# A change to a kernel

A Trainium2 kernel in raw Bass. Each change is traced through the code before it is run; then its result is given, and at the end why.

## The inputs

From the reference program:

~~~python
D_MODEL = 1024
BATCH = 1
SEQ = 1024
DEPTH = 1
N_META = 16
EPS = 1e-6
ATT_HEADS = 8
Q_LORA = 384
KV_LORA = 256
QK_NOPE = 128
QK_ROPE = 64
V_HEAD = 128
ROPE_THETA = 10000.0
ATT_WIDTH = ATT_HEADS * V_HEAD
Q_BLOCK = 128
SSM_HEADS = 16
SSM_HEAD_DIM = 64
SSM_WIDTH = SSM_HEADS * SSM_HEAD_DIM
SSM_GROUPS = 2
SSM_HEADS_PER_GROUP = SSM_HEADS // SSM_GROUPS
SSM_STATE = 128
CONV_K = 4
CHUNK = 128
CONV_DIM = SSM_WIDTH + 2 * SSM_GROUPS * SSM_STATE
MIX_WIDTH = ATT_WIDTH + SSM_WIDTH
D_FF = 4 * D_MODEL
IN_SPLITS = (Q_LORA, KV_LORA, QK_ROPE, SSM_WIDTH, CONV_DIM, SSM_HEADS)
IN_WIDTH = sum(IN_SPLITS)
IN_OFFSETS = tuple(int(v) for v in np.cumsum(IN_SPLITS)[:-1])
kernel_name = "hymba_mla_ssd_sandwich_layer"
_drawn_inputs = setup_inputs
def setup_inputs(seed: int = 0) -> dict:
    key = jax.random.key(seed)
    ks = jax.random.split(key, 24)
    f32 = jnp.float32
    def nrm(k, shape, fan_in):
        return jax.random.normal(k, shape, f32) * (fan_in ** -0.5)
    def gain(k, shape):
        return 1.0 + 0.05 * jax.random.normal(k, shape, f32)
    dt0 = jnp.exp(jax.random.uniform(ks[10], (DEPTH, SSM_HEADS), f32) * (jnp.log(0.1) - jnp.log(0.001)) + jnp.log(0.001))
    return {
        "x": jax.random.normal(ks[0], (BATCH, SEQ, D_MODEL), f32),
        "meta_tokens": jax.random.normal(ks[1], (N_META, D_MODEL), f32),
        "norm_mix_pre": gain(ks[2], (DEPTH, D_MODEL)),
        "w_in": nrm(ks[3], (DEPTH, D_MODEL, IN_WIDTH), D_MODEL),
        "q_a_norm": gain(ks[4], (DEPTH, Q_LORA)),
        "w_q_up": nrm(ks[5], (DEPTH, Q_LORA, ATT_HEADS * (QK_NOPE + QK_ROPE)), Q_LORA),
        "kv_a_norm": gain(ks[6], (DEPTH, KV_LORA)),
        "w_kv_up": nrm(ks[7], (DEPTH, KV_LORA, ATT_HEADS * (QK_NOPE + V_HEAD)), KV_LORA),
        "conv_w": nrm(ks[8], (DEPTH, CONV_K, CONV_DIM), CONV_K),
        "conv_b": 0.01 * jax.random.normal(ks[9], (DEPTH, CONV_DIM), f32),
        "dt_bias": dt0 + jnp.log(-jnp.expm1(-dt0)),
        "a_log": jnp.log(jax.random.uniform(ks[11], (DEPTH, SSM_HEADS), f32, 1.0, 16.0)),
        "d_skip": gain(ks[12], (DEPTH, SSM_HEADS)),
        "ssm_norm": gain(ks[13], (DEPTH, SSM_WIDTH)),
        "w_out": nrm(ks[14], (DEPTH, MIX_WIDTH, D_MODEL), MIX_WIDTH),
        "norm_mix_post": gain(ks[15], (DEPTH, D_MODEL)),
        "norm_mlp_pre": gain(ks[16], (DEPTH, D_MODEL)),
        "w_mlp_up": nrm(ks[17], (DEPTH, D_MODEL, D_FF), D_MODEL),
        "w_mlp_down": nrm(ks[18], (DEPTH, D_FF, D_MODEL), D_FF),
        "norm_mlp_post": gain(ks[19], (DEPTH, D_MODEL)),
    }
def setup_inputs(seed=0):
    import zlib
    import numpy as np
    out = dict(_drawn_inputs(seed))
    spreads = {}
    factors = {'q_a_norm': 8.0, 'kv_a_norm': 8.0, 'conv_b': 39.329, 'd_skip': 8.0, 'ssm_norm': 8.0}
    for name, (base, spread) in spreads.items():
        noise = np.random.default_rng([zlib.crc32(name.encode()), seed]).standard_normal(out[name].shape)
        drawn = base * np.exp(spread * noise) if base else spread * noise
        out[name] = __import__('jax').numpy.asarray(drawn.astype(out[name].dtype))
    for name, factor in factors.items():
        out[name] = (out[name] * factor).astype(out[name].dtype)
    return out
~~~

## The kernel

This version passes the check below. Parts that the changes do not touch are left out, as marked.

~~~python
import numpy as np
import concourse.bass as bass
from concourse import mybir
F32 = mybir.dt.float32
F32R = mybir.dt.float32r
BF16 = mybir.dt.bfloat16
ALU = mybir.AluOpType
ACT = mybir.ActivationFunctionType
AX = mybir.AxisListType
P = 128
D = 1024
SEQ = 1024
META = 16
POS = SEQ + META
KD = D // P
NT = SEQ // P
QL, KVL, ROPE, NOPE, VH = 384, 256, 64, 128, 128
HEADS = 8
# ... lines 19 to 21 left out
OFF_KV, OFF_KR, OFF_Z, OFF_X, OFF_DT = QL, QL + KVL, QL + KVL + ROPE, QL + KVL + ROPE + SSMW, QL + KVL + ROPE + SSMW + CONVW
SCALE = float((NOPE + ROPE) ** -0.5)
# ... lines 24 to 60 left out
def setup(nc, io):
    k = K()
    k.nc, k.io, k.sem, m = nc, io, Sems(nc), Map(nc)
# ... lines 64 to 83 left out
    k.ps = nc.alloc_psum_tensor("ps", [P, 8, 512], F32)
    dr = lambda n, s, dt: nc.dram_tensor(n, s, dt, kind="Internal").ap()
    k.d_x = dr("d_x", (SEQ, SSMW), F32)
    k.d_xm = dr("d_xm", (META, SSMW), F32)
# ... lines 88 to 95 left out
    k.d_bm = pair("d_bm", (META, GROUPS * STATE))
    k.d_qr = pair("d_qr", (HEADS * ROPE, SEQ))
# ... lines 98 to 104 left out
def by_tile(a, kk, t0=0, n=NT):
# ... lines 106 to 111 left out
def cut_block(pool, k, fam, n, width, turn=0, by_stages=0, at=None):
    pool.wait_ge(k.sem(f"{fam}_landed{n % STAGES}"), 16 * (n // STAGES + 1) + by_stages)
    src = k.stage[:, n % STAGES, 0:width]
    slot = n % RING if at is None else at
    hi, lo = k.whi[:, slot, 0:width], k.wlo[:, slot, 0:width]
    pool.tensor_tensor(hi, src, k.zero[:, 0:1].broadcast_to([P, width]), ALU.add).then_inc(k.sem(fam + "_hi"), 1)
    pool.wait_ge(k.sem(fam + "_hi"), n + 1 + turn)
    pool.tensor_tensor(lo, src, hi.bitcast(F32), ALU.subtract).then_inc(k.sem(fam + "_cut"), 1)
def cut_hi(act, k, fam, n, at=None):
    act.wait_ge(k.sem(f"{fam}_landed{n % STAGES}"), 16 * (n // STAGES + 1))
    slot = n % RING if at is None else at
    act.activation(k.whi[:, slot, :], k.stage[:, n % STAGES, :], ACT.Copy).then_inc(k.sem(fam + "_hi"), 1)
def cut_lo(dve, k, fam, n, at=None):
    slot = n % RING if at is None else at
# ... lines 126 to 132 left out
def pair_weights(sp, k, i):
    for u in range(2):
        src = k.io["w_kv_up"][0].rearrange("(k p) (g u c) -> u g p k c", p=P, g=HEADS // 2, u=2)[u]
        sp.dma_start(k.wv_f[:, :, u, :], src[i][:, :, NOPE:NOPE + VH]).then_inc(k.sem("a_v_in"), 16)
def cut_head(pool, k, h, used=None):
    for n, (src, dst, name) in enumerate(((k.wq_f, k.wq, "a_q_in"), (k.wk_f, k.wk, "a_k_in"))):
# ... lines 139 to 141 left out
        a, hi, lo = (x[:, :, :].rearrange("p a b -> p (a b)") for x in (src, *dst))
# ... lines 143 to 145 left out
def cut_pair(pool, k, i):
    pool.wait_ge(k.sem("a_v_in"), 32 * i + 32)
    a, hi, lo = (x[:, :, :, :].rearrange("p a u b -> p (a u b)") for x in (k.wv_f, *k.wv))
# ... lines 149 to 151 left out
def phase_norm(k):
    nc, sem, m, ps, io = k.nc, k.sem, k.map, k.ps, k.io
# ... lines 154 to 169 left out
    cols = [(OFF_X, 512), (OFF_X + 512, 512), (OFF_X + 1024, 512), (0, QL), (OFF_KV, KVL + ROPE), (OFF_Z, 512), (OFF_Z + 512, 512)]
    k.blocks = [win[P * kk:P * kk + P, c:c + w] for c, w in cols for kk in range(KD)]
    qr_view = wqu.rearrange("k (h c) -> k h c", h=HEADS)[:, :, NOPE:NOPE + ROPE]
# ... lines 173 to 179 left out
    with nc.Block() as block:
# ... lines 181 to 294 left out
        def _(pe):
            def turn(n):
                half, kk = n // KD, n % KD
                pe.wait_ge(sem("xn"), 2 * half + 2)
                pe.wait_ge(sem("xa"), 2 * half + 2)
                if n >= 4:
                    pe.wait_ge(sem("t_lo"), n - 3)
                for i in range(4):
                    mm = pe.transpose(ps[:, BANK[n % 4], P * i:P * i + P], xt[:, 4 * half + i, P * kk:P * kk + P], k.ident[:, :])
                mm.then_inc(sem("turned"), 1)
# ... lines 305 to 317 left out
            for n in range(4):
                turn(n)
# ... lines 320 to 323 left out
            turn(4)
            turn(5)
            for n in range(6, 2 * KD):
                turn(n)
# ... lines 328 to 354 left out
def phase_project(k):
    nc, sem, m, ps, io, hT = k.nc, k.sem, k.map, k.ps, k.io, k.hT
# ... lines 357 to 367 left out
    zs, o = m.at("zs", [P, 4, 512], F32, o)
    o_top = o
    bt = []
    for s in ("hi", "lo"):
        t, o = m.at("btok" + s, [P, NT + 1, P], F32R, o)
        bt.append(t)
    oc = k.o_work
    cqs, oc = m.at("cqs", [P, NT, QL], F32, oc)
    cks, oc = m.at("cks", [P, NT + 1, KVL + ROPE], F32, oc)
# ... lines 377 to 396 left out
    k.dend, od = m.at("dend", T9, F32, od)
# ... lines 398 to 402 left out
    rope, o = m.at("rope", [P, NT + 1, ROPE], F32, o)
# ... lines 404 to 409 left out
    k.cqT, k.ckT, k.qrT = [], [], []
    for lst, name, shape in ((k.cqT, "cqT", [P, QL // P, SEQ]), (k.ckT, "ckT", [P, KVL // P, POS])):
# ... lines 412 to 416 left out
    k.wq, k.wk, k.wv = [], [], []
# ... lines 418 to 429 left out
    for s in ("hi", "lo"):
        t, ow = m.at("wv" + s, [P, KVL // P, 2, VH], F32R, ow)
        k.wv.append(t)
    k.wv_f, ow = m.at("wv_f", [P, KVL // P, 2, VH], F32, ow)
    assert ow <= o_rope
    mt, oh = m.at("mtmp2", [P, 3, META], F32, oh)
    qro, oh = m.at("qro", [P, 2, HEADS, ROPE], F32, oh)
# ... lines 437 to 446 left out
    def chunk_used(eng, c):
        if c < 3:
            eng.wait_ge(sem("x_done"), 4 * c + 4)
        elif c == 3:
            eng.wait_ge(sem("cq_done"), NT)
        elif c == 4:
            eng.wait_ge(sem("ck_done"), NT + 1)
        else:
            eng.wait_ge(sem("z_done"), NT * (c - 4))
    def rotate_half(eng, t, half, a, b):
        eng.wait_ge(sem("qr_raw"), t + 1)
# ... lines 458 to 464 stand in the diff
        step, done = sem(f"qro_step{half}"), sem(f"qro_done{half}")
        a3, b3 = (s[:, 0:256].rearrange("p (t c) -> p t c", c=32) for s in (a, b))
        if t:
            eng.wait_ge(done, t)
        if t >= 2:
            eng.wait_ge(sem("qr_turned"), t - 1)
        eng.tensor_tensor(a3, x[half], cos, ALU.mult).then_inc(step, 1)
        eng.tensor_tensor(b3, x[1 - half], sin, ALU.mult).then_inc(step, 1)
        eng.wait_ge(step, 2 * t + 2)
        eng.tensor_tensor(qro[:, t % 2, :, 32 * half:32 * half + 32], a3, b3, ALU.add if half else ALU.subtract).then_inc(done, 1)
    with nc.Block() as block:
        @block.sync
        def _(sp):
# ... lines 478 to 496 left out
            for f in range(NX):
# ... lines 498 to 504 left out
                if 0 <= q < KD:
                    sent = sem(f"xt_sent{q % 2}")
                    sp.dma_start(k.d_x[:, P * q:P * q + P].rearrange("(t p) n -> p t n", p=P), xt[:, q % 2, 0:NT, :]).then_inc(sent, 16)
                    sp.dma_start(k.d_xm[:, P * q:P * q + P], xt[0:META, q % 2, NT, :]).then_inc(sent, 16)
                elif 0 <= q < NXT:
                    for i in range(2):
                        sp.dma_start(k.d_bm[i][:, P * (q - KD):P * (q - KD) + P], bt[i][0:META, NT, :].bitcast(F32)).then_inc(sem("btm_sent"), 16)
                g = f - 1 - KD
                if 0 <= g < GROUPS:
                    sp.wait_ge(sem("xt0_out"), f)
                    sp.wait_ge(sem("xt1_out"), f)
                    for i in range(2):
                        sp.dma_start(k.d_b[i][:, P * g:P * g + P].rearrange("(t p) n -> p t n", p=P),
                                     bt[i][:, 0:NT, :].bitcast(F32)).then_inc(sem("bt_sent"), 16)
# ... lines 519 to 526 left out
            for g in range(2 * NT):
# ... lines 528 to 530 left out
                sp.dma_start(by_tile(k.d_zT, 4 * c + j, 4 * half, 4), zs[:, g % 4, :].rearrange("p (t n) -> p t n", n=P)).then_inc(sem(f"z_sent{g % 4}"), 16)
# ... lines 532 to 561 left out
        def _(pe):
# ... lines 563 to 612 left out
            for t in range(NT + 1):
# ... lines 614 to 618 left out
                w = KVL + ROPE + SH
# ... lines 620 to 656 left out
            for n in range(13):
                bank = 4 + n % 4
                if n >= 4:
                    pe.wait_ge(sem("lat_lo"), n - 3)
                if n < 6:
                    pe.wait_ge(sem("cq_scaled"), NT)
                elif n < 10:
                    pe.wait_ge(sem("ck_scaled"), NT + 1)
                else:
                    pe.wait_ge(sem("kro_done"), 3)
                half = n % 2
                if n < 12:
                    for i in range(4):
# ... lines 670 to 672 left out
                        elif n < 10:
# ... lines 674 to 683 left out
            def turn_qr(t):
                for half in range(2):
                    pe.wait_ge(sem(f"qro_done{half}"), t + 1)
                if t < 2:
                    pe.wait_ge(sem("lat_lo"), 13)
                else:
                    pe.wait_ge(sem("qrT_lo"), t - 1)
# ... lines 691 to 702 stand in the diff
                    for a, b in PASSES:
# ... lines 704 to 712 stand in the diff
                act.wait_ge(sem("x_turned"), 3 * f + part + 1)
                src = ps[:, 6, :].rearrange("p (a b) -> p a b", b=P) if part == 0 else ps[0:META, 6, 0:P]
                if f < KD:
                    if part == 0 and f >= 2:
                        act.wait_ge(sem(f"xt_sent{f % 2}"), 32 * (f // 2))
                    dst = xt[:, f % 2, 0:4, :] if part == 0 else xt[0:META, f % 2, NT, :]
                    act.activation(dst, src, ACT.Copy).then_inc(sem(f"xt{part}_out"), 1)
                else:
                    if f > KD:
                        act.wait_ge(sem("btm_sent" if part == 2 else "bt_sent"), 32 * (f - KD))
                    dst = bt[0][:, 0:4, :] if part == 0 else bt[0][0:META, NT, :]
                    act.activation(dst, src, ACT.Copy).then_inc(sem("bt_hi"), 1)
                    if part == 0:
                        act.wait_ge(sem("x_turned"), 3 * f + 2)
                        act.activation(bt[0][:, 4:8, :], ps[:, 7, :].rearrange("p (a b) -> p a b", b=P), ACT.Copy).then_inc(sem("bt_hi"), 1)
# ... lines 728 to 769 left out
            for g in range(2 * NT):
# ... lines 771 to 780 left out
                if g == 14:
                    act.wait_ge(sem("p_diff"), 3)
                    act.activation(flat9(k.dend), flat9(pa), ACT.Exp).then_inc(sem("p_exp"), 1)
# ... lines 784 to 787 left out
                act.activation(zs[:, g % 4, :], ps[:, g % 4, :], ACT.Silu).then_inc(sem("zs_done"), 1)
            for n in range(13):
# ... lines 790 to 794 left out
                elif n < 10:
                    kk = (n - 6) // 2
                    act.activation(k.ckT[0][:, kk, META + c0:META + c0 + 512], src, ACT.Copy, scale=col(k, "kva", kk)).then_inc(sem("lat_hi"), 1)
                elif n < 12:
                    act.activation(k.krT[:, META + c0:META + c0 + 512], src, ACT.Copy).then_inc(sem("lat_hi"), 1)
                else:
                    act.wait_ge(sem("lat_mt"), 2)
                    act.activation(k.ckT[0][:, :, 0:META], mt[:, 0:2, :], ACT.Copy).then_inc(sem("lat_hi"), 1)
                    act.activation(k.krT[:, 0:META], mt[:, 2, :], ACT.Copy).then_inc(sem("lat_hi"), 1)
            def raw_qr(t):
                act.wait_ge(sem("qr_done"), t + 1)
# ... lines 806 to 810 left out
                act.activation(zs[:, t % 4, :], ps[:, t % 4, :], ACT.Copy).then_inc(sem("qr_raw"), 1)
# ... lines 812 to 821 left out
        def _(dve):
            dve.memset(pre[:, :, 0:4], 0.0).then_inc(sem("pad_set"), 1)
            dve.memset(ss[:, :], 1.0).then_inc(sem("stat_set"), 1)
            def out_x(f, parts):
# ... lines 826 to 830 left out
                for part in parts:
# ... lines 832 to 837 left out
                    if part < 2:
                        src = ps[:, 6 + part, :].rearrange("p (a b) -> p a b", b=P)
                        hi, lo = (x[:, 4 * part:4 * part + 4, :] for x in bt)
                    else:
                        src = ps[0:META, 6, 0:P]
                        hi, lo = (x[0:META, NT, :] for x in bt)
# ... lines 844 to 878 left out
            wd = [w[:, 0:KD, KVL + ROPE:KVL + ROPE + SH] for w in W]
# ... lines 880 to 895 left out
            for t in range(NT + 1):
                rows = P if t < NT else META
                dve.wait_ge(sem("ck_done"), t + 1)
                dve.tensor_copy(cks[0:rows, t, :], ps[0:rows, t % 4, 0:KVL + ROPE]).then_inc(sem("ck_raw"), 1)
                dve.tensor_copy(k.dt[0:rows, t, :], ps[0:rows, t % 4, KVL + ROPE:KVL + ROPE + SH]).then_inc(sem("ck_out"), 1)
# ... lines 901 to 954 left out
            dve.wait_ge(sem("kro_done"), 2)
            dve.tensor_copy(kro[:, :, ROPE:P], kro[:, :, 0:ROPE]).then_inc(sem("kro_done"), 1)
            tables(dve)
            for n in range(13):
                c0 = 512 * (n % 2)
                src = ps[:, 4 + n % 4, :]
                if n == 12:
# ... lines 962 to 967 left out
                    dve.tensor_tensor(k.ckT[1][:, :, 0:META], mt[:, 0:2, :], k.ckT[0][:, :, 0:META].bitcast(F32), ALU.subtract).then_inc(sem("lat_m"), 1)
                    low = k.krT[ROPE:P, 0:META]
                    dve.tensor_tensor(low, mt[ROPE:P, 2, :], low.bitcast(F32), ALU.subtract).then_inc(sem("lat_lo"), 1)
# ... lines 971 to 975 left out
                elif n < 10:
                    kk = (n - 6) // 2
                    hi, lo = (x[:, kk, META + c0:META + c0 + 512] for x in k.ckT)
                    w = col(k, "kva", kk)
                else:
                    hi = lo = k.krT[ROPE:P, META + c0:META + c0 + 512]
                    src, w = ps[ROPE:P, 4 + n % 4, :], 1.0
                dve.scalar_tensor_tensor(lo, src, w, hi.bitcast(F32), ALU.mult, ALU.subtract).then_inc(sem("lat_lo"), 1)
            def low_qr(t):
                dve.wait_ge(sem("qrT_hi"), t + 1)
                if t >= 2:
                    dve.wait_ge(sem(f"qr_sent{t % 2}"), 32 * (t // 2))
                dve.tensor_tensor(k.qrT[1][:, t % 2, :, :], ps[:, 4 + t % 2, :].rearrange("p (a b) -> p a b", b=P), k.qrT[0][:, t % 2, :, :].bitcast(F32),
# ... lines 989 to 997 stand in the diff
    c = k.sem(name + "_step")
    n = 4 * turn
    if turn:
        dve.wait_ge(k.sem(name + "_done"), 2 * turn)
# ... lines 1002 to 1005 left out
    dve.wait_ge(k.sem(name + "_done"), 2 * turn + 1)
# ... lines 1007 to 1014 left out
def scan_maps(k):
# ... lines 1016 to 1026 left out
    k.xh0, o = pair("xdt0_", [P, SSMW], o)
    k.es, o = m.at("es", [P, 2, 512], F32, o)
# ... lines 1029 to 1036 left out
    k.bt, o = pair("s_bt", [P, GROUPS * STATE], o)
    k.sel, o = m.at("sel", [P, 4, 2, P], F32R, o)
    k.zs, o = m.at("s_z", [P, SSMW], F32, o)
# ... lines 1040 to 1045 left out
def by_heads(a):
    return a.rearrange("p (h c) -> p h c", c=SHD)
def per_head(a, rows=P):
    return a.unsqueeze(2).broadcast_to([rows, SH, SHD])
WO_ORDER = [0, 1, 2, 3, 4, 5, 6, 7, 12, 13, 14, 15, 8, 9, 10, 11]
def phase_attend(k):
    nc, sem, m, ps, io = k.nc, k.sem, k.map, k.ps, k.io
# ... lines 1053 to 1059 left out
    for u in range(2):
        kT[u], o = pair(f"kT{u}", [P, POS], o)
        qT[u], o = pair(f"qT{u}", [P, SEQ], o)
        if u == 0:
            qr[0], o = pair("qr0", [P, SEQ], o)
            both, o = m.at("v", [P, 2, 2, NT + 1, VH], F32R, o)
# ... lines 1066 to 1073 left out
    wq, wk, wv = k.wq, k.wk, k.wv
# ... lines 1075 to 1081 left out
    TURN, OUT, PROJ = 4, 6, 7
# ... lines 1083 to 1086 left out
    def of_block(b):
        return [(i, x) for i, x in enumerate(batches) if x[0] == b]
# ... lines 1089 to 1107 stand in the diff
    AT = (0, 5, 10, 15, 20, 24, 28, NP, NP)
    VPIECES = 5
    V_AT = {3: (0, 1), 4: (2, 3), 5: (4,)}
    with nc.Block() as block:
        @block.sync
        def _(sp):
            def rotated(h, u):
                for i in range(2):
                    for c in range(2):
                        sp.dma_start(qr[u][i][ROPE * c:ROPE * c + ROPE, :].bitcast(F32),
                                     k.d_qr[i].rearrange("(h c) t -> h c t", c=ROPE)[h]).then_inc(sem("a_qr_in"), 16)
            def outputs(h, g):
                sp.wait_ge(sem("a_o_lo"), 2 * h + g + 2)
# ... lines 1121 to 1127 left out
            def store_piece(p):
                t, j = p // 4, p % 4
                for dst, (lo, hi), done, sent in ((k.d_xh, k.xp[0:2], "xp_lo", "xp_sent"), (k.d_xw, k.xp[2:4], "xp_wlo", "xp_wsent")):
                    sp.wait_ge(sem(done), p + 1)
                    for d, src in ((dst[0], hi), (dst[1], lo)):
                        sp.dma_start(d.rearrange("(t p) (j n) -> t j p n", p=P, n=256)[t, j], src[:, :].bitcast(F32)).then_inc(sem(sent), 16)
                if p + 2 < NP:
                    load_piece(p + 2)
# ... lines 1136 to 1141 stand in the diff
                    pair_weights(sp, k, pairs + 1)
                if left >= 2:
# ... lines 1144 to 1146 left out
                if left >= 1:
                    sp.wait_ge(sem("a_s"), NT * h + 1)
                    rotated(h + 1, 1 - u)
# ... lines 1150 to 1155 stand in the diff
            rotated(0, 0)
            head_weights(sp, k, 1)
            load_piece(0)
            load_piece(1)
# ... lines 1160 to 1172 stand in the diff
                sp.dma_start(k.bT[i][:, :, :].bitcast(F32), k.d_bt[i][0]).then_inc(sem("s_bT_in"), 16)
            for i in range(2):
                sp.dma_start(k.cT[i][:, :, :].bitcast(F32), k.d_ct[i][0]).then_inc(sem("s_cT_in"), 16)
            sp.wait_ge(sem("p_xw"), 1)
            sp.dma_start(k.zs[:, :].rearrange("p (k n) -> p k n", n=P), k.d_zT[0]).then_inc(sem("s_z_in"), 16)
# ... lines 1178 to 1181 left out
            for i in range(2):
                sp.dma_start(k.bt[i][:, :].bitcast(F32), rows_of(k.d_b[i], 0)).then_inc(sem("s_bt_in"), 16)
            for i in range(2):
                sp.dma_start(k.xh0[i][:, :].bitcast(F32), rows_of(k.d_xh[i], 0)).then_inc(sem("s_xh_in0"), 16)
# ... lines 1186 to 1189 left out
        def _(pool):
            def next_head(h):
                cut_head(pool, k, h, lambda n: pool.wait_ge(sem("a_proj"), PIECES * (h - 1) + (PIECES if n else 4)))
            for x in v:
                pool.memset(x[:, :, NT, :].bitcast(F32), 0.0).then_inc(sem("a_v_set"), 1)
            def weighted(p):
# ... lines 1196 to 1202 left out
                if p:
                    pool.wait_ge(sem("xp_sent"), 32 * p)
# ... lines 1205 to 1209 left out
                if p:
                    pool.wait_ge(sem("xp_wsent"), 32 * p)
                pool.tensor_tensor(four(df), four(a), by(k.dend), ALU.mult).then_inc(sem("xp_w"), 1)
# ... lines 1213 to 1216 left out
            for h in range(HEADS - 1):
# ... lines 1218 to 1221 left out
                if h % 2 == 0 and h < HEADS - 2:
                    pool.wait_ge(sem("a_vproj"), VPIECES * (h // 2) + VPIECES)
# ... lines 1224 to 1226 left out
            pool.wait_ge(sem("a_proj"), PIECES * HEADS)
            pool.wait_ge(sem("a_vproj"), VPIECES * HEADS // 2)
            for sent in ("xp_sent", "xp_wsent"):
                pool.wait_ge(sem(sent), 32 * NP)
            pool.memset(k.one[:, :], 1.0).then_inc(sem("s_one"), 1)
            pool.memset(k.sel[:, :, :, :].bitcast(F32), 0.0).then_inc(sem("s_sel0"), 1)
            pool.wait_ge(sem("s_sel0"), 1)
            pool.wait_ge(sem("s_pick"), 1)
# ... lines 1235 to 1240 stand in the diff
                                   k.heads[:, 4 * q:4 * q + 4].unsqueeze(2).broadcast_to([P, 4, P]), ALU.mult).then_inc(sem("s_run"), 1)
            pool.wait_ge(sem("a_o"), 2 * HEADS - 2)
# ... lines 1243 to 1247 left out
        @block.tensor
        def _(pe):
# ... lines 1250 to 1259 stand in the diff
                        for a, b in PASSES:
                            mm = pe.matmul(pbank, wq[a][:, kk, :], k.cqT[b][:, kk, 512 * c:512 * c + 512],
                                           start=(kk == 0 and (a, b) == (0, 0)), stop=(kk == KQ - 1 and a == 1))
                else:
                    c0, w = TC[c]
                    for kk in range(KK):
                        for a, b in PASSES:
                            mm = pe.matmul(ps[:, bank, 0:w], wk[a][:, kk, :], k.ckT[b][:, kk, c0:c0 + w],
                                           start=(kk == 0 and (a, b) == (0, 0)), stop=(kk == KK - 1 and a == 1))
                mm.then_inc(sem("a_proj"), 1)
            def values(i, n):
# ... lines 1271 to 1282 stand in the diff
                n, s0 = width(b), start(b)
                if b == 0:
                    pe.wait_ge(sem("a_qr_in"), 64 * h + 64)
                if b in NEED:
                    pe.wait_ge(sem("a_e_lo"), NE * h + NEED[b])
                if b >= 2 or not first:
# ... lines 1289 to 1292 left out
                for i, (c0, c1) in enumerate(tiles):
# ... lines 1294 to 1301 left out
                    pe.matmul(out, qT[u][0][:, q], kT[u][1][:, c0:c1], start=False, stop=False)
                    pe.matmul(out, qT[u][1][:, q], kT[u][0][:, c0:c1], start=False, stop=False)
# ... lines 1304 to 1314 stand in the diff
                        c0 = 0 if p0 + j == 0 else META + P * (p0 + j - 1)
                        mm = pe.transpose(ps[:, turn_bank(b, i), P * j:P * j + P], prob[:, b % 4, c0:c0 + P], k.ident[:, :])
                    mm.then_inc(sem("a_t"), 1)
            def weigh(h, i, u, g):
                pe.wait_ge(sem("a_t_lo"), NB * h + (first_batch[4] if g == 0 else NB))
                pe.wait_ge(sem("a_o_lo"), 2 * h + g + 1)
                if g == 0 and u == 0:
                    pe.wait_ge(sem("a_v_lo"), VPIECES * i + VPIECES)
                last = 4 * g + 3
                for j in range(-1, last + 1):
                    vt = NT if j < 0 else j
                    c0 = P * max(0, j - 4 * g)
                    for a, b in PASSES:
                        mm = pe.matmul(ps[:, OUT, c0:512], v[a][:, u, vt, :], pT[b][:, j + 1, c0:512],
                                       start=(j < 0 and (a, b) == (0, 0)), stop=(j == last and a == 1))
                mm.then_inc(sem("a_o"), 1)
            def scan_start(b):
                if b == 3:
                    pe.wait_ge(sem("s_dup"), 1)
                    pe.wait_ge(sem("a_e_lo"), NE * HEADS)
                    for j in range(2):
                        mm = pe.transpose(ps[:, PROJ, P * j:P * j + P], k.dup[:, j, :, :].rearrange("p a b -> p (a b)"), k.ident[:, :])
                    mm.then_inc(sem("s_run_turned"), 1)
                if b in (5, 6):
                    g = b - 5
                    pe.wait_ge(sem("p_xwlo"), 1)
# ... lines 1341 to 1344 left out
                    for a, b_ in PASSES:
                        mm = pe.matmul(ps[:, PROJ, :], k.bt[a][0:META, P * g:P * g + P], k.xh0[b_][0:META, 512 * g:512 * g + 512],
                                       start=(a == 0 and b_ == 0), stop=(a == 1))
                    mm.then_inc(sem("p_state"), 1)
            def late(h, i, u, more):
                for b in range(3, NT):
                    scores(h, u, b)
                    if not more:
                        scan_start(b)
# ... lines 1354 to 1359 stand in the diff
                    turn(h, b - 2)
                    for n in V_AT.get(b, ())[1:] if u == 0 else ():
                        values(i, n)
            def next_early(h, i, u):
                piece(h + 1, 1 - u, 2)
                scores(h + 1, 1 - u, 0)
                turn(h, NT - 2)
                scores(h + 1, 1 - u, 1)
                piece(h + 1, 1 - u, 3)
                turn(h, NT - 1)
                scores(h + 1, 1 - u, 2)
                piece(h + 1, 1 - u, 4)
                weigh(h, i, u, 1)
                turn(h + 1, 0)
            for n in range(PIECES):
                piece(0, 0, n, True)
            for b in range(3):
                scores(0, 0, b, True)
            turn(0, 0)
# ... lines 1379 to 1381 left out
                    next_early(2 * i + u, i, u)
            late(HEADS - 2, HEADS // 2 - 1, 0, True)
# ... lines 1384 to 1390 stand in the diff
            def high(h, b):
                for i, (_, p0, np_) in of_block(b):
# ... lines 1393 to 1399 left out
                               accum_out=sm[:, b:b + 1]).then_inc(sem("a_exp"), 1)
            def out(h, g):
# ... lines 1402 to 1410 stand in the diff
                src, dst = evac_v(n)
                act.activation(dst[0], src, ACT.Copy).then_inc(sem("a_v_hi"), 1)
            def late(h, i, u, more):
                for b in range(3, NT):
                    for n in V_AT.get(b, ())[:1] if u == 0 else ():
                        values(i, n)
                    if b in (5, 6):
                        exp(h, b)
                        if more:
                            piece(h + 1, 1 - u, b - 5)
# ... lines 1421 to 1427 left out
                    if not more:
                        scan_start(b)
            def scan_start(b):
                xwm = k.es[0:META, :, :].rearrange("p a b -> p (a b)")
# ... lines 1432 to 1437 stand in the diff
                    act.wait_ge(sem("s_st"), 1)
                    act.activation(k.sth[0][:, :], k.state[:, :], ACT.Copy).then_inc(sem("s_sthi"), 1)
            def next_early(h, u):
                piece(h + 1, 1 - u, 2)
                exp(h + 1, 0)
                high(h, NT - 2)
                piece(h + 1, 1 - u, 3)
                high(h, NT - 1)
                exp(h + 1, 1)
                piece(h + 1, 1 - u, 4)
# ... lines 1448 to 1451 left out
            for n in range(PIECES):
                piece(0, 0, n, FIRST_BANKS[n])
# ... lines 1454 to 1467 left out
        def _(dve):
            dve.memset(bias[:, 0:1], 0.0).then_inc(sem("a_o_lo"), 1)
# ... lines 1470 to 1488 left out
                                      ALU.subtract).then_inc(sem("a_t_lo"), 1)
# ... lines 1490 to 1497 stand in the diff
            def values(i, n):
                dve.wait_ge(sem("a_v_hi"), VPIECES * i + n + 1)
# ... lines 1500 to 1506 stand in the diff
                    dve.wait_ge(sem("a_proj"), PIECES * HEADS)
                    dve.wait_ge(sem("a_vproj"), VPIECES * HEADS // 2)
                    for i in range(2):
# ... lines 1510 to 1523 stand in the diff
                    dve.tensor_copy(k.state[:, 512 * g:512 * g + 512], ps[:, PROJ, :]).then_inc(sem("s_st" if g else "p_st"), 1)
# ... lines 1525 to 1527 left out
            def late(h, i, u, more):
                for b in range(3, NT):
                    if not more and b == 3:
# ... lines 1531 to 1538 left out
                    if more and b in (5, 6):
                        piece(h + 1, 1 - u, b - 5)
# ... lines 1541 to 1545 left out
                    if not more:
                        scan_start(b)
            def next_early(h, u):
                most(h + 1, 0)
                normalise(h, NT - 1)
                piece(h + 1, 1 - u, 2)
                low(h, NT - 2)
                most(h + 1, 1)
                piece(h + 1, 1 - u, 3)
# ... lines 1555 to 1558 left out
                piece(h + 1, 1 - u, 4)
# ... lines 1560 to 1562 left out
            for n in range(PIECES):
                piece(0, 0, n, FIRST_BANKS[n])
# ... lines 1565 to 1589 left out
def phase_rest(k):
    nc, sem, m, ps, io = k.nc, k.sem, k.map, k.ps, k.io
# ... lines 1592 to 1623 left out
    run, state, sth, es = k.run, k.state, k.sth, k.es
    bT, cT, bt, sel, zs, pick, one = k.bT, k.cT, k.bt, k.sel, k.zs, k.pick, k.one
    y, o = m.at("s_y", [P, 2, SSMW], F32, k.o_scan)
    xh1, o = pair("xdt1_", [P, SSMW], o)
    xh = (k.xh0, xh1)
# ... lines 1629 to 1660 left out
    dt, acum, nacum, dend, cdec = k.dt, k.acum, k.nacum, k.dend, k.cdec
    ss, v, s_, r, t_, bias = k.st
    rg = dend[:, 0, :]
    W = (k.whi, k.wlo)
    PASSES = ((0, 0), (0, 1), (1, 0))
    heads, by_head = by_heads, per_head
    half = lambda a, g: a[:, 512 * g:512 * g + 512]
# ... lines 1668 to 1686 left out
    def bank_of(n, first):
# ... lines 1688 to 1704 left out
    def table(x, c):
        return [n for n, (y, _) in enumerate(TABLES) if y is x][c]
# ... lines 1707 to 1714 left out
    def room(x, c):
        return [y[:, 2 * c:2 * c + 2, :] for y in next(b for a, b in ROOM if a is x)]
    with nc.Block() as block:
        @block.sync
        def _(sp):
# ... lines 1720 to 1727 left out
            def load_z(t):
                sp.dma_start(zs[:, :].rearrange("p (k n) -> p k n", n=P), k.d_zT[t]).then_inc(sem("s_z_in"), 16)
# ... lines 1730 to 1735 left out
            def load_bt(t):
                for i in range(2):
                    sp.dma_start(bt[i][:, :].bitcast(F32), rows(k.d_b[i], t)).then_inc(sem("s_bt_in"), 16)
# ... lines 1739 to 1763 left out
            def up_blocks(n0, n1):
                for n in range(n0, n1):
                    if n < STAGES:
                        sp.wait_ge(sem("u_cut"), 2 * RING)
                    elif n < 2 * STAGES:
# ... lines 1769 to 1887 left out
        def _(pool):
            def gate(t, g):
# ... lines 1890 to 1895 left out
                pool.tensor_tensor(part, part, half(zs, g), ALU.mult).then_inc(sem("s_gz"), 1)
# ... lines 1897 to 1933 left out
            def combined(G, dst, a, b, op, need):
                pool.wait_ge(sem("x_raw"), of_sub(G, 8, need))
                pool.tensor_tensor(raw(dst), raw(a), raw(b), op).then_inc(sem("x_raw"), 1)
# ... lines 1937 to 1982 left out
        def _(pe):
# ... lines 1984 to 2031 left out
            def update(t):
# ... lines 2033 to 2035 left out
                for g in range(GROUPS):
                    for a, b in PASSES:
                        mm = pe.matmul(ps[:, g, :], bt[a][:, P * g:P * g + P], half(xwh[b], g), start=(a == 0 and b == 0), stop=(a == 1))
# ... lines 2039 to 2137 left out
            def turn(t):
                pe.wait_ge(sem("m_hn"), t + 1)
                if t < 2:
                    pe.wait_ge(sem("m_add"), 4)
                else:
                    pe.wait_ge(sem("m_lo"), 2 * t - 2)
                for c in range(2):
                    for j in range(4):
                        kk = 4 * c + j
                        mm = pe.transpose(ps[:, TURN_BANKS[t % 2][c], P * j:P * j + P], hn[:, t % 2, P * kk:P * kk + P], k.ident[:, :])
                    mm.then_inc(sem("m_turned"), 1)
            def up_bank(g, n, first):
                j, at = place(n)
                if first and n < FT:
# ... lines 2152 to 2154 left out
                for kk in range(KD):
                    soon = first and kk < EARLY
                    if n == 0 and soon:
                        pe.wait_ge(sem("e_cut"), kk + 1)
                    elif n == 0:
                        pe.wait_ge(sem("v_cut"), RING * g + kk + 1 - EARLY)
                    for a, b in PASSES:
                        block_w = early[:, kk, a, :] if soon else W[a][:, kk, :]
                        mm = pe.matmul(ps[:, bank_of(n, first), :], block_w[:, P * j:P * j + P], HM[b][:, kk, at],
# ... lines 2164 to 2211 left out
            for i in range(2, len(UNITS)):
                mm_unit(i)
                if i in TURNS:
                    turn(TURNS[i])
# ... lines 2216 to 2218 left out
            turn(NT - 2)
            up_bank(0, 2, True)
            turn(NT - 1)
# ... lines 2222 to 2249 left out
        def _(act):
# ... lines 2251 to 2264 left out
            def expo(t, q):
# ... lines 2266 to 2268 left out
                for j in range(4):
                    mm = act.activation(es[:, q % 2, P * j:P * j + P], ps[:, SEG[q % 2], P * j:P * j + P], ACT.Exp, bias=nacum[:, t, 4 * q + j:4 * q + j + 1])
# ... lines 2271 to 2359 left out
            def high(g, n, first=False):
                j, at = place(n)
                act.wait_ge(sem("v_up"), UP * g + n + 1)
                bank = ps[:, bank_of(n, first), :]
# ... lines 2364 to 2479 left out
        def _(dve):
            def mul(t, q):
# ... lines 2482 to 2484 left out
                e = es[:, q % 2, :].rearrange("p (a b) -> p a b", b=P)
# ... lines 2486 to 2491 left out
            def skipped(t, q):
# ... lines 2493 to 2495 left out
                for e in range(2):
                    own = slice(64 * e, 64 * e + 64)
                    dst = y[own, t % 2, 2 * P * q:2 * P * q + 2 * P].rearrange("p (r l) -> p r l", l=P)
# ... lines 2499 to 2618 left out
            def step(dst, a, b, op, raw=None):
# ... lines 2620 to 2624 left out
                dve.tensor_tensor(dst, a, b, op).then_inc(sem("x_tstep"), 1)
# ... lines 2626 to 2872 left out
~~~

## The check

Each version is built for the chip and then run in the instruction-level simulator with its race detector on. The run must end, and the outputs must be finite and agree with the reference within bounds. A version can fail by a data race, a semaphore race, a deadlock, NaN or inf, wrong values, a read of memory that it has not written, or a refusal by the build. The simulator fills memory that was never written with NaN and refuses most reads of bytes that still belong to an earlier tile.

## Change 1, to the kernel above

~~~diff
--- before.py
+++ after.py
@@ -458,7 +458,7 @@
         if t == 0:
             eng.wait_ge(sem("rope_in"), 16)
             eng.wait_ge(sem("kro_done"), 2)
-        q = zs[:, t % 4, :].rearrange("p (h c) -> p h c", c=ROPE)
+        q = (zs[:, t % 4, :] if half else ps[:, t % 4, :]).rearrange("p (h c) -> p h c", c=ROPE)
         x = (q[:, :, 0:32], q[:, :, 32:64])
         cos = rope[:, t, 0:32].unsqueeze(1).broadcast_to([P, HEADS, 32])
         sin = rope[:, t, 32:64].unsqueeze(1).broadcast_to([P, HEADS, 32])
@@ -691,12 +691,13 @@
                 for i in range(4):
                     mm = pe.transpose(ps[:, 4 + t % 2, P * i:P * i + P], qro[:, t % 2, 2 * i:2 * i + 2, :].rearrange("p a b -> p (a b)"), k.ident[:, :])
                 mm.then_inc(sem("qr_turned"), 1)
-            pe.wait_ge(sem("lat_lo"), 13)
+            pe.wait_ge(sem("lat_lo"), 6)
             for t in range(NT):
                 if t < 4:
                     pe.wait_ge(sem("zs_done"), 2 * NT)
                 else:
                     pe.wait_ge(sem("qr_raw"), t - 3)
+                    pe.wait_ge(sem("qro_step0"), 2 * (t - 3))
                 for kk in range(KQ):
                     if t == 0:
                         pe.wait_ge(sem("w_cut"), nb + kk + 1)
@@ -704,9 +705,10 @@
                         mm = pe.matmul(ps[:, t % 4, :], k.cqT[a][:, kk, P * t:P * t + P], W[b][:, (nb + kk) % RING, :],
                                        start=(kk == 0 and (a, b) == (0, 0)), stop=(kk == KQ - 1 and a == 1))
                 mm.then_inc(sem("qr_done"), 1)
-                if t:
-                    turn_qr(t - 1)
-            turn_qr(NT - 1)
+                if t >= 2:
+                    turn_qr(t - 2)
+            for t in (NT - 2, NT - 1):
+                turn_qr(t)
         @block.scalar
         def _(act):
             def out_x(f, part):
@@ -989,9 +991,10 @@
                                   ALU.subtract).then_inc(sem("qrT_lo"), 1)
             for t in range(NT):
                 rotate_half(dve, t, 0, ta, tb)
-                if t:
-                    low_qr(t - 1)
-            low_qr(NT - 1)
+                if t >= 2:
+                    low_qr(t - 2)
+            for t in (NT - 2, NT - 1):
+                low_qr(t)
             dve.wait_ge(sem("p_exp"), 1)
             dve.tensor_tensor(k.dend[:, :, :], k.dend[:, :, :], k.dt[:, :, :], ALU.mult).then_inc(sem("p_dtd"), 1)
 def rotate(dve, k, x1, x2, cos, sin, a, b, out1, out2, name, turn):
@@ -1089,19 +1092,23 @@
     FIRST_BANKS = (7, 6, 5, 4, 2)
     PIECE = (("q", 0), ("k", 0), ("k", 1), ("q", 1), ("k", 2))
     NEED = {0: 2, 2: 3, 4: 4, 5: 5}
+    def piece_bank(n):
+        return OUT if n == 2 else PROJ
     def turn_bank(b, i):
         return OUT if b == NT - 1 and i == NB - 1 else TURN + i % 2
-    def evacs(n, u, bank=PROJ):
+    def evacs(n, u, bank):
         pbank = ps[:, bank, :]
         kind, c = PIECE[n]
         if kind == "q":
             return [(pbank, [x[:, 512 * c:512 * c + 512] for x in qT[u]])]
         c0, w = TC[c]
         return [(ps[:, bank, 0:w], [x[:, c0:c0 + w] for x in kT[u]])]
+    def v_bank(n):
+        return (OUT, PROJ)[n % 2]
     def evac_v(n):
         if n == VPIECES - 1:
-            return ps[0:META, OUT, 0:2 * VH].rearrange("p (u c) -> p u c", u=2), [x[0:META, :, NT, :] for x in v]
-        return ps[:, OUT, :].rearrange("p (t u c) -> p t u c", t=2, u=2), [x[:, :, 2 * n:2 * n + 2, :].rearrange("p u t c -> p t u c") for x in v]
+            return ps[0:META, v_bank(n), 0:2 * VH].rearrange("p (u c) -> p u c", u=2), [x[0:META, :, NT, :] for x in v]
+        return ps[:, v_bank(n), :].rearrange("p (t u c) -> p t u c", t=2, u=2), [x[:, :, 2 * n:2 * n + 2, :].rearrange("p u t c -> p t u c") for x in v]
     PIECES = 5
     NE = PIECES
     NP = 4 * NT
@@ -1136,6 +1143,14 @@
             def pieces(h, first, last):
                 for p in list(range(AT[h], AT[h + 1]))[first:last]:
                     store_piece(p)
+            def meta_loads():
+                for sent in ("xp_sent", "xp_wsent"):
+                    sp.wait_ge(sem(sent), 32 * NP)
+                sp.wait_ge(sem("a_proj"), PIECES * HEADS)
+                sp.wait_ge(sem("a_vproj"), VPIECES * HEADS // 2)
+                sp.dma_start(k.zs[0:META, :], k.d_xm).then_inc(sem("s_start_in"), 16)
+                for i in range(2):
+                    sp.dma_start(k.bt[i][0:META, :].bitcast(F32), k.d_bm[i]).then_inc(sem("s_start_in"), 16)
             def head(h, u, left, pairs=None):
                 if pairs is not None:
                     sp.wait_ge(sem("a_v_cut"), 2 * pairs + 2)
@@ -1150,6 +1165,8 @@
                 pieces(h, 2, 3)
                 outputs(h, 0)
                 pieces(h, 3, None)
+                if left == 1:
+                    meta_loads()
                 outputs(h, 1)
             for q in range(2):
                 sp.wait_ge(sem(f"qr_sent{q}"), 32 * NT // 2)
@@ -1160,13 +1177,6 @@
             for h in range(HEADS - 2):
                 head(h, h % 2, 2, h // 2 if h % 2 == 0 else None)
             head(HEADS - 2, 0, 1)
-            for sent in ("xp_sent", "xp_wsent"):
-                sp.wait_ge(sem(sent), 32 * NP)
-            sp.wait_ge(sem("a_proj"), PIECES * HEADS)
-            sp.wait_ge(sem("a_vproj"), VPIECES * HEADS // 2)
-            sp.dma_start(k.zs[0:META, :], k.d_xm).then_inc(sem("s_start_in"), 16)
-            for i in range(2):
-                sp.dma_start(k.bt[i][0:META, :].bitcast(F32), k.d_bm[i]).then_inc(sem("s_start_in"), 16)
             for n in range(STAGES):
                 load_block(sp, k, "u", n, k.wo_blocks[n])
             for i in range(2):
@@ -1235,6 +1245,11 @@
             for e in range(2):
                 pool.tensor_tensor(k.sel[:, :, e, 64 * e:64 * e + 64], k.pick[:, :].bitcast(F32).unsqueeze(2).broadcast_to([P, 4, 64]),
                                    k.zero[:, 0:4].unsqueeze(2).broadcast_to([P, 4, 64]), ALU.add).then_inc(sem("s_sel"), 1)
+            xm, xwm = k.zs[0:META, :], k.es[0:META, :, :].rearrange("p a b -> p (a b)")
+            pool.wait_ge(sem("s_start_in"), 16 * 3)
+            pool.tensor_tensor(by_heads(xwm), by_heads(xm), per_head(k.dend[0:META, NT, :], META), ALU.mult).then_inc(sem("p_xw"), 1)
+            pool.wait_ge(sem("p_xwhi"), 1)
+            pool.tensor_tensor(k.xh0[1][0:META, :], xwm, k.xh0[0][0:META, :].bitcast(F32), ALU.subtract).then_inc(sem("p_xwlo"), 1)
             pool.wait_ge(sem("s_run_lo"), 1)
             for q in range(SH // 4):
                 pool.tensor_tensor(k.run[0][:, 4 * q:4 * q + 4, :], k.turned[:, 0, :].bitcast(F32).unsqueeze(1).broadcast_to([P, 4, P]),
@@ -1250,10 +1265,12 @@
             def piece(h, u, n, first=False):
                 if n < 2:
                     pe.wait_ge(sem("a_cut"), 4 * h + 2 + 2 * n)
-                bank = FIRST_BANKS[n] if first else PROJ
+                bank = FIRST_BANKS[n] if first else piece_bank(n)
                 pbank = ps[:, bank, :]
-                if not first:
-                    pe.wait_ge(sem("a_e_lo"), NE * h + n)
+                if not first and n == 2:
+                    pe.wait_ge(sem("a_o_lo"), 2 * h)
+                elif not first:
+                    pe.wait_ge(sem("a_e_lo"), NE * h + (2 if n == 3 else n))
                 kind, c = PIECE[n]
                 if kind == "q":
                     for kk in range(KQ):
@@ -1271,12 +1288,14 @@
                 if n == 0:
                     pe.wait_ge(sem("a_v_cut"), 2 * i + 2)
                     pe.wait_ge(sem("a_o_lo"), 4 * i + 1)
+                elif n == 1:
+                    pe.wait_ge(sem("a_e_lo"), 2 * NE * i + NE)
                 else:
-                    pe.wait_ge(sem("a_v_lo"), VPIECES * i + n)
+                    pe.wait_ge(sem("a_v_lo"), VPIECES * i + n - 1)
                 for j, c0 in [(0, 0)] if n == VPIECES - 1 else [(j, META + P * (2 * n + j)) for j in range(2)]:
                     for kk in range(KK):
                         for a, b in PASSES:
-                            mm = pe.matmul(ps[:, OUT, 2 * VH * j:2 * VH * j + 2 * VH], k.ckT[a][:, kk, c0:c0 + P], wv[b][:, kk, :, :].rearrange("p u c -> p (u c)"),
+                            mm = pe.matmul(ps[:, v_bank(n), 2 * VH * j:2 * VH * j + 2 * VH], k.ckT[a][:, kk, c0:c0 + P], wv[b][:, kk, :, :].rearrange("p u c -> p (u c)"),
                                            start=(kk == 0 and (a, b) == (0, 0)), stop=(kk == KK - 1 and a == 1))
                 mm.then_inc(sem("a_vproj"), 1)
             def scores(h, u, b, first=False):
@@ -1304,11 +1323,13 @@
                     for a in range(2):
                         mm = pe.matmul(out, qr[u][a][:, q], k.krT[:, c0:c1], start=False, stop=(a == 1))
                 mm.then_inc(sem("a_s"), 1)
-            def turn(h, b):
+            def turn(h, b, more=True):
                 pe.wait_ge(sem("a_p"), NT * h + b + 1)
                 for i, (_, p0, np_) in of_block(b):
                     if turn_bank(b, i) == OUT:
                         pe.wait_ge(sem("a_o_lo"), 2 * h + 2)
+                        if more:
+                            pe.wait_ge(sem("a_e_lo"), NE * h + NE + 3)
                     elif i >= 2:
                         pe.wait_ge(sem("a_t_lo"), NB * h + i - 1)
                     for j in range(np_):
@@ -1354,6 +1375,8 @@
                     for n in V_AT.get(b, ())[:1] if u == 0 else ():
                         values(i, n)
                     if more and b in (5, 6):
+                        if b == 5 and u == 0:
+                            pe.wait_ge(sem("a_v_lo"), VPIECES * i + 4)
                         piece(h + 1, 1 - u, b - 5)
                     if b == 6:
                         weigh(h, i, u, 0)
@@ -1384,7 +1407,7 @@
             next_early(HEADS - 2, HEADS // 2 - 1, 0)
             late(HEADS - 1, HEADS // 2 - 1, 1, False)
             for b in (NT - 2, NT - 1):
-                turn(HEADS - 1, b)
+                turn(HEADS - 1, b, False)
             weigh(HEADS - 1, HEADS // 2 - 1, 1, 1)
         @block.scalar
         def _(act):
@@ -1402,9 +1425,9 @@
                 act.wait_ge(sem("a_o"), 2 * h + g + 1)
                 act.wait_ge(sem(f"a_sent{g}"), 32 * h + 1)
                 act.activation(oT[0][:, g, :], ps[:, OUT, :], ACT.Copy).then_inc(sem("a_o_hi"), 1)
-            def piece(h, u, n, bank=PROJ):
+            def piece(h, u, n, bank=None):
                 act.wait_ge(sem("a_proj"), PIECES * h + n + 1)
-                for src, dst in evacs(n, u, bank):
+                for src, dst in evacs(n, u, piece_bank(n) if bank is None else bank):
                     act.activation(dst[0], src, ACT.Copy).then_inc(sem("a_e_hi"), 1)
             def values(i, n):
                 act.wait_ge(sem("a_vproj"), VPIECES * i + n + 1)
@@ -1432,6 +1455,7 @@
                 if b == 3:
                     act.wait_ge(sem("s_run_turned"), 1)
                     act.activation(k.turned[:, :, :].rearrange("p a b -> p (a b)"), ps[:, PROJ, 0:2 * P], ACT.Copy).then_inc(sem("s_run_hi"), 1)
+                if b == 4:
                     act.wait_ge(sem("p_xw"), 1)
                     act.activation(k.xh0[0][0:META, :], xwm, ACT.Copy).then_inc(sem("p_xwhi"), 1)
                 if b == NT - 1:
@@ -1490,8 +1514,8 @@
             def out(h, g):
                 dve.wait_ge(sem("a_o_hi"), 2 * h + g + 1)
                 dve.tensor_tensor(oT[1][:, g, :], ps[:, OUT, :], oT[0][:, g, :].bitcast(F32), ALU.subtract).then_inc(sem("a_o_lo"), 1)
-            def piece(h, u, n, bank=PROJ):
-                e = evacs(n, u, bank)
+            def piece(h, u, n, bank=None):
+                e = evacs(n, u, piece_bank(n) if bank is None else bank)
                 dve.wait_ge(sem("a_e_hi"), NE * h + n + 1)
                 for src, dst in e:
                     dve.tensor_tensor(dst[1], src, dst[0].bitcast(F32), ALU.subtract).then_inc(sem("a_e_lo"), 1)
@@ -1500,7 +1524,6 @@
                 src, dst = evac_v(n)
                 dve.tensor_tensor(dst[1], src, dst[0].bitcast(F32), ALU.subtract).then_inc(sem("a_v_lo"), 1)
             def scan_start(b):
-                xm, xwm = k.zs[0:META, :], k.es[0:META, :, :].rearrange("p a b -> p (a b)")
                 if b == 2:
                     for sent in ("xp_sent", "xp_wsent"):
                         dve.wait_ge(sem(sent), 32 * NP)
@@ -1510,14 +1533,10 @@
                         mm = dve.tensor_copy(k.dup[:, :, i, :], k.acum[:, 0:NT, :].rearrange("p (j a) b -> p j (a b)", j=2))
                     mm.then_inc(sem("s_dup"), 1)
                     dve.tensor_tensor(k.pick[:, :], k.heads[:, SH:SH + 4], k.heads[:, SH + 4:SH + 8], ALU.add).then_inc(sem("s_pick"), 1)
-                    dve.wait_ge(sem("s_start_in"), 16 * 3)
-                    dve.tensor_tensor(by_heads(xwm), by_heads(xm), per_head(k.dend[0:META, NT, :], META), ALU.mult).then_inc(sem("p_xw"), 1)
                 if b == 3:
                     dve.wait_ge(sem("s_run_hi"), 1)
                     low = k.turned[64:P, :, :]
                     dve.tensor_tensor(low, ps[64:P, PROJ, 0:2 * P].rearrange("p (a b) -> p a b", b=P), low.bitcast(F32), ALU.subtract).then_inc(sem("s_run_lo"), 1)
-                    dve.wait_ge(sem("p_xwhi"), 1)
-                    dve.tensor_tensor(k.xh0[1][0:META, :], xwm, k.xh0[0][0:META, :].bitcast(F32), ALU.subtract).then_inc(sem("p_xwlo"), 1)
                 if b in (5, 6):
                     g = b - 5
                     dve.wait_ge(sem("p_state"), g + 1)
~~~

### Trace

1. The hunks in order:
 - `rotate_half`: half 0 reads PSUM bank t%4, half 1 reads `zs`.
 - PE rope-query loop: `lat_lo` 13 becomes 6, `qro_step0` wait added, `turn_qr` lags two.
 - DVE: `low_qr` lags two.
 - `piece_bank`, `v_bank`, `evacs`, `evac_v`: piece 2 moves to OUT (bank 6), odd value pieces to PROJ (bank 7).
 - SP: `meta_loads` moves into `head(6)`, before `outputs(h, 1)`.
 - Pool: gains `p_xw` and `p_xwlo`.
 - PE: waits change in `piece`, `values`, `turn`, `late`.
 - ACT: `p_xwhi` moves from b=3 to b=4.
 - DVE: loses `p_xw`, `p_xwlo` and the `s_start_in` wait.

2. Half 0 is issued by DVE with `ta, tb`. One operand is PSUM and the cosine or sine is SBUF, which is legal for VectorE. It waits `qr_raw` t+1, so the ACT copy of that bank is complete. Can PE overwrite the bank early? At t=4, `qro_step0` must reach 2, both products of t=0. At t=7 it must reach 8, both products of t=3. DVE alone increments this semaphore, twice per t. ACT cannot reach t+4 in that bank before PE does, so ACT and DVE do not meet there.

3. `lat_lo` 6: the six cqT low parts are written for n=0..5, so cqT is complete. PE had already waited for 9 at n=12. The matmuls use banks 0–3, guarded by `zs_done` 16. Banks 4 and 5 are still guarded by `lat_lo` 13 inside `turn_qr(0)` and `turn_qr(1)`.

4. Could the lag of two lock? PE runs matmuls 0, 1, 2, turn 0, matmul 3, turn 1, matmul 4, turn 2. DVE runs rotate 0, 1, 2, low 0, rotate 3, low 1. Rotate 2 needs `qr_turned` 1, which turn 0 gives. Turn 2 needs `qrT_lo` 1, given by low 0 after rotate 2, which on PE needs only matmul 2 and turn 0. Turn 3 needs `qrT_lo` 2, after rotate 3 and turn 1. The tail turns 6 and 7 need `qrT_lo` 5 and 6, from lows 4 and 5. Rotations 6 and 7 need turns 4 and 5, all issued earlier. The ACT loop order is left out. A copy of one or two tiles ahead meets no cycle in these counts.

5. Piece 2 in OUT: `piece(h+1, .., 2)` waits `a_o_lo` 2(h+1). The opening memset gives 1 and `out(h,0)` brings 2h+2, so group 0 has left OUT. Then `turn(h, 7)` puts its last batch in OUT and waits `a_e_lo` 5h+8 = 5(h+1)+3, the low part of piece 2. For h=6 that is 38 of 40. `weigh(h,1)` waits for every `a_t_lo`. For head 7, `more` is False and no next piece exists.

6. Does that new wait lock? DVE does `most(h+1,0)`, `normalise(h,7)`, piece 2. The scores it needs precede turn 7 on PE. ACT does piece 2 first. The position of `out(h,0)` on ACT must precede `high(h,7)`, since turn 7 already needed 2h+2, and printed `next_early` has no such call before it. DVE's position is left out.

7. PROJ order: piece 3 waits 5h+2, so piece 1 is out. Piece 4 waits 5h+4, so piece 3 is out. Piece 1 waits 5h+1. Piece 0 waits 5h, the previous head's piece 4. Value pieces: n=0 waits `a_o_lo` 4i+1, which is `out(2i-1,1)`. n=1 waits `a_e_lo` 10i+5, all pieces of head 2i. n=2, 3, 4 wait `a_v_lo` 5i+1, 5i+2, 5i+3, releasing value pieces 0, 1, 2 in the same alternating bank. For i=0, bank 6 held first piece 1 and bank 7 first piece 0, and `NEED[2]` = 3 covers the former. Before piece 0 of an odd head, `a_v_lo` 5i+4 frees value piece 3 from PROJ. Before `weigh(h,0)`, 5i+5 frees OUT. ACT and DVE share the same bank functions, so evacuation addresses match.

8. `meta_loads`: AT[6]=28 and AT[7]=32, so all pieces were stored before `xp_sent` 1024 is waited. `a_proj` 40 comes from `piece(7,4)` and needs no output of head 6, group 1. What is lost is the implied `a_o_lo` 15 before the loads. `k.sel`, allocated between `k.bt` and `k.zs`, is already written by Pool under only the projection and store waits. Exact offsets are left out.

9. Pool `p_xw`: `s_start_in` 48 covers three loads, and the earlier `s_pick` wait places it after DVE's head 7 entry. It writes `k.es` under the same store and projection waits as before. All operands are SBUF, legal for GpSimd. ACT waits `p_xw`, Pool waits `p_xwhi`, then writes `xh0[1]`. SP reloads `zs` only after `p_xw`. No step in that chain needs `s_run_lo`.

10. That last fact raises a question. `p_xwlo` once followed `s_run_lo` on DVE, so PE's wait at b=5 implied that DVE had finished reading PROJ. Now Pool signals it before waiting `s_run_lo`. Can PE write state into PROJ while DVE reads `ps[64:P, PROJ]`? Pool's signal needs ACT's `p_xwhi` in `scan_start(4)`, at the end of ACT iteration 4. ACT's exponent of block 4 needs DVE's maximum of block 4, which DVE issues after its `scan_start(3)` if maxima belong to their own iteration. The Trainium skill's PSUM page calls the Vector queue strict FIFO, which supports that link. The lines placing `most` and `exp` for b=4, and PE lines 1341–1344 before the state matmul, are left out. The printed lines do not establish a race.

11. Lock check for that chain: PE at b=5 waits Pool, Pool waits ACT iteration 4, which needs PE work up to iteration 4. DVE no longer waits for the meta load. The chain runs forward only.

12. Weighing: bank hand-overs and counts agree on first, middle and last heads. The riskiest new access is the state matmul into PROJ against DVE's low read, closed through `p_xwhi` at b=4 and the block-4 maximum if placed as step 10 describes. Second is the earlier meta load. The forecast is a pass, with a PROJ race as the main alternative.

Verdict before the run: it passes the check (chance of passing: 72 in 100).

### Result

The version passed the check. It also gave the right result on a Trainium2 chip.

## Why change 1 passed

A near version failed with a data race:

~~~text
PsumBankConflict: PSUM bank conflict (core 0): DVE READ(ps) and the earlier Activation READ(ps) both use PSUM bank 0, partitions 0-31, and nothing orders them: the earlier instruction is Activation instruction #162 and engine DVE is only synchronized with Activation instructions through #161.
Prior Instruction I-3519 : ACT Activation wait:S[z_sent0]>=64 out=[dt.float32@zs_666_set:[[2048, 128], [1, 512]]] in=[dt.float32@ps_set:[[4096, 128], [1, 512]], 0, 1, 0] func=ActivationFunctionType.Copy  update:S[qr_raw]++1
[cut]
~~~

From that version to this one:

~~~diff
--- before.py
+++ after.py
@@ -455,5 +455,5 @@
             eng.wait_ge(sem("z_done"), NT * (c - 4))
     def rotate_half(eng, t, half, a, b):
-        eng.wait_ge(sem("qr_raw" if half else "qr_done"), t + 1)
+        eng.wait_ge(sem("qr_raw"), t + 1)
         if t == 0:
             eng.wait_ge(sem("rope_in"), 16)
~~~

The tightest place is the first product in `rotate_half`. With half 0 it now reads `ps[:, t % 4, :]` on DVE, while ACT reads the same bank in `act.activation(zs[:, t % 4, :], ps[:, t % 4, :], ACT.Copy)`. The ACT copy starts once `qr_done` shows the matmuls are finished, and in the near version the DVE read could start at that same point.

The line that keeps them apart is `eng.wait_ge(sem("qr_raw"), t + 1)`, because the ACT copy itself raises `qr_raw`. The near version waited on `qr_done` for half 0. Its message names this pair: a DVE read of bank 0 and Activation instruction #162, I-3519, whose update is `S[qr_raw]++1`, with DVE synchronized only through #161. Two reads suffice. The message states this, and the Trainium skill's PSUM page says ScalarE and VectorE reads of one bank and quadrant collide on trn2.

The next writer is held too. PE waits `qr_raw` at t - 3 and `qro_step0` at 2 * (t - 3), so at t = 4 both products of tile 0 are done, and at t = 7 those of tile 3. Removing the `qro_step0` wait: not run.

The trace in hindsight. The forecast was right. Step 2 decided it: the `qr_raw` wait puts the DVE read after the ACT copy, and `qro_step0` holds PE back, with 2 at t = 4 and 8 at t = 7. Steps 6, 8 and 10 leaned on left-out lines: the DVE place of `out(h, 0)`, the map offsets, and the places of `most` and `exp` for block 4. The pass shows no deadlock in the run and no race reported on those accesses; which unseen line orders the PROJ read before the state matmul stays unshown. The last step ranked that PROJ read as the riskiest access, while the near version broke at the place step 2 had closed.

To carry over. When a VectorE operand moves from an SBUF copy back to the PSUM bank that ScalarE copies from, check that the reader waits for that copy's own semaphore and not just the matmul's, and that the next matmul into the bank waits for the new reader.
